# A change to a kernel

A Trainium2 kernel in raw Bass. Each change is traced through the code before it is run; then its result is given, and at the end why.

## The inputs

From the reference program:

~~~python
D_MODEL = 1024
BATCH = 1
SEQ = 512
DEPTH = 1
DEC_BATCH = 8
DEC_SEQ = 1
PAST_LEN = 4096
PAGE_SIZE = 128
CHUNK = 128
A_HEADS = 8
A_HEAD_DIM = D_MODEL // A_HEADS
A_WIDTH = A_HEADS * A_HEAD_DIM
B_HEAD_DIM = 64
B_HEADS = D_MODEL // B_HEAD_DIM
B_WIDTH = B_HEADS * B_HEAD_DIM
W_LORA = 64
A_LORA = 64
G_LORA = 128
SHIFT_WIDTH = 3 * B_WIDTH + W_LORA + A_LORA + G_LORA
OFF_U = 0
OFF_V = A_WIDTH
OFF_SHIFT = 2 * A_WIDTH
OFF_GATE_A = OFF_SHIFT + SHIFT_WIDTH
OFF_GATE_B = OFF_GATE_A + D_MODEL
IN_COLS = OFF_GATE_B + D_MODEL
N_GROUPS = 4
EXPERTS_PER_GROUP = 8
N_EXPERTS = N_GROUPS * EXPERTS_PER_GROUP
TOP_K = 2
D_EXPERT = 256
RMS_EPS = 1e-6
LN_EPS = 1e-5
GN_EPS = 64e-5
kernel_name = 'hybrid_sgu_rwkv7_hmoe_step'
~~~

## The kernel

This version passes the check below. Parts that the changes do not touch are left out, as marked.

~~~python
import math
from collections import namedtuple
from contextlib import ExitStack
import concourse.bass as bass
from concourse import mybir
F32 = mybir.dt.float32
I32 = mybir.dt.int32
ALU = mybir.AluOpType
ACT = mybir.ActivationFunctionType
AX = mybir.AxisListType
P = 128
D = 1024
NK = D // P
TP = 512
TS = 8
T = TP + TS
TH = T // 2
NT = TP // P
HD = 64
NP = D // P
CH = 64
NC = TP // CH
G = 2
GP = NP // G
# ... lines 25 to 27 left out
SHIFT = 3 * D + 256
NSH = SHIFT // P
# ... lines 30 to 32 left out
NG = 4
EG = NE // NG
DE = 256
CAP = P // 2
# ... lines 37 to 48 left out
SETS = 3
# ... lines 50 to 54 left out
    def __init__(self, eng, sem, base=0):
        self.eng, self.sem, self.n, self.base = eng, sem, 0, base
    def did(self, ins):
        ins.then_inc(self.sem, 1)
        self.n += 1
    def wait(self):
        self.eng.wait_ge(self.sem, self.base + self.n)
# ... lines 62 to 70 left out
        step.did(eng.scalar_tensor_tensor(out=t, in0=t, scalar=-0.5, in1=x, op0=ALU.mult, op1=ALU.mult))
        step.wait()
        step.did(eng.scalar_tensor_tensor(out=y, in0=t, scalar=1.5, in1=y, op0=ALU.add, op1=ALU.mult))
# ... lines 74 to 79 left out
    start, rows = VEC[name]
    return m.vecs[:, start:start + rows]
def open_phase(nc):
# ... lines 83 to 90 left out
    return ctx, (lambda n, s, d=F32: ctx.enter_context(nc.sbuf_tensor(n, s, d))), \
        (lambda n, s, d=F32: ctx.enter_context(nc.psum_tensor(n, s, d))), sem
def constants(eng, m, step, s_ident, wide):
    def select(view, op, base, pattern, cm, fill):
        step.wait()
        step.did(eng.affine_select(out=view, in_=view, compare_op=op, fill=fill, base=base,
                                   pattern=pattern, channel_multiplier=cm))
# ... lines 98 to 111 left out
        rows = m.causal[HD * half:HD * (half + 1), :]
        select(rows[:, 0:CH], ALU.is_gt, 0, [[1, CH]], -1, 0.0)
        select(rows[:, CH:P], ALU.is_ge, 0, [[1, CH]], -1, 0.0)
    for n, b in enumerate((1,) + LEVELS):
        above = n == 0
        part = wide[:, n, :].rearrange("p (a two b) -> p a two b", two=2, b=b)[:, :, 1 if above else 0, :]
# ... lines 118 to 123 left out
    for half in range(2):
        own = slice(HD * half, HD * (half + 1))
# ... lines 126 to 132 left out
    step.did(eng.scalar_tensor_tensor(out=out, in0=diff[:, :], scalar=mu, in1=cols[:, 1:T + 1],
                                      op0=ALU.mult, op1=ALU.add))
    step.wait()
def first_rows(eng, m, pair, own, sem):
    other = slice(HD, P) if own.start == 0 else slice(0, HD)
    which = own.start // HD
    first = m.cum[own, pair, 0:CH]
    then = m.cum[own, pair, 1:CH + 1]
    eng.tensor_tensor(m.bk[own, pair, own], m.br[own, pair, 0:CH], m.pi[own, pair, :], ALU.mult).then_inc(sem, 1)
    eng.tensor_tensor(m.bk[own, pair, other], m.k[own, pair, 0:CH], m.pi[own, pair, :], ALU.mult).then_inc(sem, 1)
    eng.tensor_tensor(m.L[own, pair, which, 0:CH], m.kk[own, pair, 0:CH], first, ALU.mult).then_inc(sem, 1)
    eng.tensor_tensor(m.L[own, pair, which, CH:P], m.r[own, pair, 0:CH], then, ALU.mult).then_inc(sem, 1)
# ... lines 145 to 169 left out
def state_update(eng, m, step, j):
    part = slice(8 * j, 8 * j + 8)
# ... lines 172 to 187 left out
def product(eng, bank, w, x, first=True, last=True):
# ... lines 189 to 208 left out
def phase_inputs(nc, m, a):
    ctx, sb, ps, sem = open_phase(nc)
    with ctx:
# ... lines 212 to 214 left out
        before = [sb(f"rk_before{e}", [P, T]) for e in range(2)]
# ... lines 216 to 227 left out
        rows = m.k_flat[:, 0:P]
# ... lines 229 to 239 left out
        s_w = [sem(f"r_w{n}") for n in range(SETS)]
# ... lines 241 to 245 left out
        lo, hi = slice(0, HD), slice(HD, P)
# ... lines 247 to 249 left out
        psv, pst, psw, ps0 = pss[:, 0], pss[:, 1], psp[0], psz[:, 0, TH:TH + NP]
        s_x = [sem(f"t_x{j}") for j in range(NT + 1)]
        s_vec, s_sq, s_ms, s_rstd, s_scaled, s_xt, s_xe, s_zero, s_table, s_vt, s_ve, s_shift, s_ident, s_const = \
# ... lines 253 to 270 left out
        def _(eng):
# ... lines 272 to 281 left out
            eng.wait_ge(s_w[0], 16)
# ... lines 283 to 295 left out
            for s in range(1, RKV_SETS):
                eng.wait_ge(s_w[s % SETS], 16 * (s // SETS) + 16)
# ... lines 298 to 309 left out
        def _(eng):
            for j in range(NT):
                eng.dma_start(x_tile[j], a["x_prompt"][0, j * P:(j + 1) * P, :]).then_inc(s_x[j], 16)
            eng.dma_start(x_tile[NT], a["x_sample"][:, 0, :]).then_inc(s_x[NT], 16)
            for name in VEC_NAMES[NVEC_ACT:]:
                load_vec(eng, name)
            for n in range(2):
                at = OFF_SHIFT + 3 * D + n * P
                eng.dma_start(lora_w[:, n], w_cols(a["w_in"], slice(at, at + P))).then_inc(s_lora_w[n], 16)
            eng.dma_start(ws[:, :, :], a["sgu_w_s"][0].rearrange("h t s -> t h s")).then_inc(s_ws, 16)
            def load(s):
                first = OFF_SHIFT + RKV[s % 3] * D + s // 3 * 2 * P
                eng.dma_start(w[:, s % SETS], w_cols(a["w_in"], slice(first, first + 2 * P))).then_inc(s_w[s % SETS], 16)
# ... lines 323 to 340 left out
        def _(eng):
            def turn_x(at, j):
                n = P if j < NT else TS
                if at < 3:
                    eng.wait_ge(s_scaled, at + 1)
                else:
                    eng.wait_ge(s_scaled_late, at - 2)
                for h in range(2):
                    if at >= 2:
                        eng.wait_ge(s_xe, 2 * (at - 2) + h + 1)
                    for k in range(4):
                        kk = 4 * h + k
                        last = eng.transpose(psx[2 * (at % 2) + h][:, k * n:(k + 1) * n], x_tile[j][:, kk * P:(kk + 1) * P],
                                             m.ident[0:n, 0:n])
                    last.then_inc(s_xt, 1)
            eng.wait_ge(s_ident, 1)
            eng.wait_ge(s_vec, 16 * len(VEC))
            eng.transpose(psv[:, 0:NVEC], rows[0:NVEC, :], m.ident[0:NVEC, 0:NVEC]).then_inc(s_vt, 1)
# ... lines 359 to 410 left out
            for s in range(RKV_SETS):
                b, p, sums, ws_done = rkv_blocks(m, w, s), s // 3 * 2, 5 * s, 4 * s
                eng.wait_ge(s_w[s % SETS], 16 * (s // SETS) + 16)
# ... lines 414 to 447 left out
        def _(eng):
            eng.wait_ge(s_zero, 1)
# ... lines 450 to 454 left out
            for j in range(NT + 1):
                n = P if j < NT else TS
                eng.wait_ge(s_x[j], 16)
# ... lines 458 to 463 left out
            for j in range(2, NT):
                eng.activation(x_tile[j], x_tile[j], ACT.Copy, scale=rstd[:, j:j + 1]).then_inc(s_scaled_late, 1)
            def turned(s):
                eng.wait_ge(s_prod, 7 * s + 1)
                if s >= 2:
                    eng.wait_ge(s_mixed, 2 * (s - 2) + 2)
                eng.activation(cols[s % 2][0][:, late], bank_x[:, 0:TH], ACT.Copy).then_inc(s_t1, 1)
            for n in range(2):
                eng.wait_ge(s_lp, n + 1)
                eng.activation(split(xcols[:, n, 1:T + 1]), halves(psl[n]), ACT.Copy).then_inc(s_le, 1)
# ... lines 474 to 476 left out
                if n == 0:
                    eng.activation(m.lora_in[0:HD, :], xs[0:HD, 0, :], ACT.Tanh).then_inc(s_lora, 1)
                    eng.activation(m.lora_in[HD:P, :], xs[HD:P, 0, :], ACT.Copy).then_inc(s_lora, 1)
# ... lines 480 to 492 left out
            def kept_sums(p):
                eng.wait_ge(s_bo, p + 1)
                eng.activation(split(ta[p % 2][:, :]), halves(psz), ACT.Copy).then_inc(s_bo_read, 1)
# ... lines 496 to 521 left out
            def shifted(s, e):
# ... lines 523 to 531 left out
                eng.activation(before[e][:, 1:TP], src[:, 1:TP], ACT.Copy, scale=mu).then_inc(s_before, 1)
            def first_block(s):
                eng.wait_ge(s_prod, 7 * s + 3)
                eng.activation(cols[s % 2][0][:, early], bank_x[:, 0:TH], ACT.Copy).then_inc(s_xf, 1)
# ... lines 536 to 571 left out
        def _(eng):
# ... lines 573 to 585 left out
            eng.memset(ms[:, :], 1.0).then_inc(s_zero, 1)
# ... lines 587 to 591 left out
            eng.tensor_copy(m.vecs[:, :], psv[:, 0:NVEC]).then_inc(s_ve, 1)
# ... lines 593 to 616 left out
            step.did(eng.tensor_tensor(prev[:, :, :], m.shift_prev[:, 0:3 * NP, :],
                                       vec(m, "rwkv_mu")[:, 0:3 * NP].unsqueeze(2).to_broadcast([P, 3 * NP, TS]), ALU.mult))
# ... lines 619 to 686 left out
            def products(p):
                eng.wait_ge(s_mixed, 2 * (p // 2 * 3 + 1) + p % 2 + 1)
                step.wait()
                for own, other in ((lo, hi), (hi, lo)):
                    last = eng.scalar_tensor_tensor(out=m.v[other, p, :], in0=m.r[own, p, :], scalar=vec(m, "r_k")[own, p:p + 1],
                                                    in1=m.k[own, p, :], op0=ALU.mult, op1=ALU.mult)
# ... lines 693 to 751 left out
                if i == NP // 2 - 1:
                    scaled(p)
                c21(s + 2)
            p, s = NP - 2, RKV_SETS - 1
            c12(s)
            scaled(p + 1)
            values(p)
            bonus(p)
            values(p + 1)
            eng.wait_ge(s_ex, NP)
            eng.wait_ge(s_norm_used, NP)
            first_rows(eng, m, NP - 1, lo, s_first)
            bonus(p + 1)
def load_uv(eng, m, a, slot, h):
    for n, off in enumerate((OFF_V, 0)):
        eng.dma_start(m.w_uv[:, slot, n], w_cols(a["w_in"], slice(h * P + off, h * P + off + P))).then_inc(m.s_uv[slot], 16)
def phase_chunks(nc, m, a):
    ctx, sb, ps, sem = open_phase(nc)
    with ctx:
        pi, L, bk = m.pi, m.L, m.bk
# ... lines 772 to 799 stand in the diff
        def b4(ap):
            return ap[:, 0:GP * P].rearrange("p (n c) -> p n c", c=P)
# ... lines 802 to 811 stand in the diff
            return m.cum[:, :, c * (CH + 1) + first:c * (CH + 1) + last]
        def a_rows(eng, c, rows, which):
            eng.tensor_tensor(L[rows, :, which, 0:CH], m.kk[rows, :, tokens(c)], running(c, 0, CH)[rows], ALU.mult)\
               .then_inc(s_ar, 1)
        def r_rows(eng, c, rows, which):
            eng.tensor_tensor(L[rows, :, which, CH:P], m.r[rows, :, tokens(c)], running(c, 1, CH + 1)[rows], ALU.mult)\
               .then_inc(s_ar, 1)
        def b_k_rows(eng, c, rows):
            at = tokens(c)
            others = hi if rows == lo else lo
            eng.tensor_tensor(bk[rows, :, rows], m.br[rows, :, at], pi[rows, :, :], ALU.mult).then_inc(s_bk, 1)
            eng.tensor_tensor(bk[rows, :, others], m.k[rows, :, at], pi[rows, :, :], ALU.mult).then_inc(s_bk, 1)
# ... lines 824 to 935 stand in the diff
            scores(0, 1)
# ... lines 937 to 954 stand in the diff
                    corrected(c, g)
                if c + 1 < NC:
                    scores(c + 1, 1)
                for g in range(G):
                    new_state(c, g)
                for g in range(G):
                    new_y(c, g)
# ... lines 962 to 968 stand in the diff
            product(eng, m.psv[:, 0], first_v[:, 0:NK // 2, :], x.a11, last=False).then_inc(m.s_hp, 1)
            eng.wait_ge(s_t2, 2 * (NK // 2))
            product(eng, m.psv[:, 1], m.t2_first, x.s2, last=False).then_inc(m.s_hp, 1)
        @block.scalar
        def _(eng):
            def exponentials(c):
                if c > 1:
                    eng.wait_ge(s_bk, c * 4 - 4)
                eng.activation(pi[:, :, :], running(c, 1, CH + 1), ACT.Exp, scale=-1.0).then_inc(s_pi, 1)
                eng.wait_ge(s_pi, c)
                eng.activation(running(c, 0, CH + 1), running(c, 0, CH + 1), ACT.Exp).then_inc(s_px, 1)
            eng.activation(V[:, 1, :].rearrange("p (b n) -> p b n", b=TS), m.lw_sample[:, :, :].rearrange("p n b -> p b n"),
                           ACT.Exp).then_inc(s_lw, 1)
            for n, t in ((0, m.r), (2, m.k), (3, m.v), (4, m.kk), (5, m.br)):
# ... lines 983 to 1076 stand in the diff
                        eng.wait_ge(s_rhs[1], c + 1)
                        a_rows(eng, c + 1, lo, 0)
                    if lv == 3 and c + 1 < NC:
                        eng.wait_ge(s_ry[0], c + 1)
                        eng.wait_ge(s_ry[1], c + 1)
                        r_rows(eng, c + 1, lo, 0)
                if c + 1 < NC:
                    masked_n(c + 1, 0)
                    masked_k(c + 1, 0, hi, 0)
                for g in range(G):
                    corrected(c, g)
                if c + 1 < NC:
                    masked_k(c + 1, 0, lo, 1)
                    masked_n(c + 1, 1)
# ... lines 1091 to 1109 stand in the diff
            for g in range(G):
                eng.sem_inc(s_s0[g], 2)
            for g in range(G):
# ... lines 1113 to 1120 stand in the diff
                eng.wait_ge(s_rhs[0], c + 1)
                eng.wait_ge(s_rhs[1], c + 1)
                a_rows(eng, c + 1, hi, 1)
                eng.wait_ge(s_ry[0], c + 1)
                eng.wait_ge(s_ry[1], c + 1)
# ... lines 1126 to 1136 stand in the diff
            for k in range(NK // 2):
                eng.tensor_tensor(first_u[:, k, :], first_u[:, k, :], first_v[:, k, :], ALU.subtract).then_inc(s_t2, 1)
            eng.wait_ge(s_t2, NK // 2)
            for k in range(NK // 2):
                eng.tensor_tensor(m.t2_first[:, k, :], first_u[:, NK // 2 + k, :], first_u[:, k, :], ALU.subtract).then_inc(s_t2, 1)
        @block.sync
        def _(eng):
            for h in range(2):
                load_uv(eng, m, a, h, h)
            eng.wait_ge(s_sh_e, 1)
            eng.dma_start(a["new_shift_prompt"][0, 0].rearrange("(c p) -> c p", p=P), sh[0:NSH, 0, :]).then_inc(s_out, 16)
            eng.dma_start(a["new_shift_sample"][0, 0:2].rearrange("t (c p) -> (t c) p", p=P), sh[NSH:3 * NSH, 0, :]).then_inc(s_out, 16)
            for n in range(1, 3):
                eng.dma_start(a["new_shift_sample"][0, 3 * n - 1:3 * n + 2].rearrange("t (c p) -> (t c) p", p=P), sh[:, n, :])\
                   .then_inc(s_out, 16)
            eng.wait_ge(s_sto, G)
            eng.dma_start(a["new_wkv_prompt"][0, 0].rearrange("(n e) i j -> i n e j", e=2),
                          sto[:, :, :].rearrange("i n (e j) -> i n e j", e=2)).then_inc(m.s_wkv, 16)
            eng.wait_ge(s_out, 64)
def phase_gating(nc, m, a):
    ctx, sb, ps, sem = open_phase(nc)
    with ctx:
# ... lines 1159 to 1165 left out
        st = sb("uv_st", [P, NT + 1, 6])
# ... lines 1167 to 1174 left out
        bank_x, bank_y = m.psv[:, 0], m.psv[:, 1]
        bank_w = ps("uv_psw3", [P, 512])
        pst = ps("uv_pst", [P, 512])
        psx = ps("uv_psx", [P, 512])
        psw = ps("uv_psw", [P, 512])
        pss = ps("uv_pss", [P, 512])
        kept = ps("uv_kept", [P, 512])
        (s_row, s_bias, s_xf, s_gv, s_gu, s_t, s_t1, s_sum, s_mv, s_ln, s_rs, s_vn, s_sp, s_ya, s_step, s_zero, s_eps, s_cv,
# ... lines 1183 to 1185 left out
        r, wd, k, v, aa, b = (m.sv[:, n, :] for n in range(6))
        aa_kept, wr_kept = kept[:, 0:HD], kept[:, HD:2 * HD]
        part = lambda j: slice(8 * j, 8 * j + 8)
        over_i = lambda x: x.unsqueeze(1).to_broadcast([P, 8, HD])
        early, late = slice(0, TH), slice(TH, T)
# ... lines 1191 to 1219 left out
        def _(eng):
            def turn_v(h):
# ... lines 1222 to 1225 left out
                for c in range(NT):
                    eng.transpose(pst[:, c * P:(c + 1) * P], gv[:, h % 2, c * P:(c + 1) * P], m.ident[:, :])
                eng.transpose(psx[0:TS, 0:P], gv[:, h % 2, TP:T], m.ident[:, :]).then_inc(s_t, 1)
            def spatial(h):
# ... lines 1230 to 1234 left out
                eng.transpose(psw[:, 0:TS], vns[0:TS, h * P:(h + 1) * P], m.ident[0:TS, 0:TS]).then_inc(s_sp, 1)
# ... lines 1236 to 1290 left out
        def _(eng):
# ... lines 1292 to 1297 left out
            for h in range(NP + 1):
# ... lines 1299 to 1302 left out
                eng.activation(tile_a(h)[:, late], bank_x[:, 0:TH], ACT.Copy).then_inc(s_t1, 1)
# ... lines 1304 to 1312 left out
        def _(eng):
# ... lines 1314 to 1337 left out
            def turned(c):
                return pst[:, c * P:(c + 1) * P] if c < NT else psx[0:TS, 0:P]
# ... lines 1340 to 1397 left out
            eng.memset(mv[:, :, :], 1.0).then_inc(s_zero, 1)
            eng.wait_ge(s_zero, 1)
# ... lines 1400 to 1427 left out
def load_set(eng, m, a, i):
# ... lines 1429 to 1432 left out
    eng.dma_start(m.w_set[:, i % SETS], w_cols(src, slice(first, first + 2 * P))).then_inc(m.s_set[i % SETS], 16)
def phase_merge(nc, m, a):
    ctx, sb, ps, sem = open_phase(nc)
    with ctx:
# ... lines 1437 to 1449 left out
        turned, means, squares = psq[:, 0:HD], psq[:, HD:2 * HD], psq[:, 2 * HD:3 * HD]
# ... lines 1451 to 1458 left out
        lo, hi = slice(0, HD), slice(HD, P)
# ... lines 1460 to 1589 left out
        def _(eng):
# ... lines 1591 to 1601 left out
            for i in range(1, n_sets):
# ... lines 1603 to 1610 left out
                eng.activation(dst[:, 0, late], bank_x[:, 0:TH], ACT.Copy).then_inc(s_t1, 1)
# ... lines 1612 to 1618 left out
                if p < NP:
# ... lines 1620 to 1622 left out
                    eng.activation(split(og[:, p % 3, :]), halves(psl), ACT.Copy).then_inc(s_og, 1)
                    eng.wait_ge(s_og, p + 1)
                    eng.activation(ogs[:, p, :], og[:, p % 3, TP:T], ACT.Copy).then_inc(s_ogs, 1)
# ... lines 1626 to 1814 left out
def load_gate_up(eng, m, a, x, expert, halved=False):
    for half, sem in enumerate(m.s_gate_up[x][:1 + halved]):
        rows = slice(half * NK // 2, (half + 1) * NK // 2) if halved else slice(0, NK)
# ... lines 1818 to 1827 left out
def phase_tail(nc, m, a):
    ctx, sb, ps, sem = open_phase(nc)
    NTT = NT + 1
    NL = NG + NE
    with ctx:
# ... lines 1833 to 1919 left out
        s_x = [sem(f"o_in{j}") for j in range(NTT)]
        s_tok = [sem(f"o_tok{j}") for j in range(NTT)]
        s_keep = [sem(f"o_keep{j}") for j in range(NTT)]
        (s_w, s_o, s_os, s_lo, s_x2, s_sq, s_ms, s_xn, s_t1, s_t2, s_ts, s_te, s_te2, s_tes, s_r, s_lg, s_rts, s_zero,
         s_step) = (sem("o_" + n) for n in ("w", "o", "os", "lo", "x2", "sq", "ms", "xn", "t1", "t2", "ts", "te", "te2",
                                            "tes", "r", "lg", "rts", "zero", "step"))
        s_io, s_mb, s_rank, s_pick, s_slot, s_tot, s_listed, s_need, s_over, s_listed_x, s_d, s_e, s_exp, s_passes = \
            (sem("g_" + n) for n in ("io", "mb", "rank", "pick", "slot", "tot", "listed", "need", "over", "listed_x", "d",
                                     "e", "exp", "passes"))
        s_in = [sem(f"e_x{n}") for n in range(2)]
        s_y = [sem(f"e_y{n}") for n in range(2)]
# ... lines 1931 to 1939 left out
        at = {j: i for i, j in enumerate(order)}
# ... lines 1941 to 1951 left out
        def _(eng):
            for j in range(NT):
                eng.dma_start(x2w[:, j, :], a["x_prompt"][0, j * P:(j + 1) * P, :]).then_inc(s_x[j], 16)
            eng.dma_start(x2s[0:TS, :], a["x_sample"][:, 0, :]).then_inc(s_x[NT], 16)
# ... lines 1956 to 1998 left out
            eng.wait_ge(s_y[0], n * 16 + NE // 2 * 16)
            eng.wait_ge(s_y[1], NE // 2 * 16)
# ... lines 2001 to 2304 left out
        def _(eng):
# ... lines 2306 to 2349 left out
            to = xgT[:, 0, :, 0:CAP].rearrange("p (h q) s -> p q h s", h=2)
# ... lines 2351 to 2416 left out
        def _(eng):
# ... lines 2418 to 2449 left out
            def choose(group):
# ... lines 2451 to 2460 left out
                w32, b4, b32, most = trial[:, 0:count, :], q4[:, 0:count, :], marks[:, 0:count, :], mx[:, 0:count]
# ... lines 2462 to 2511 left out
            def turned(at):
                eng.tensor_copy(xgT[:, at, 4:8, :], psT[:, 1, :].rearrange("p (k s) -> p k s", s=P)).then_inc(s_xgT, 1)
# ... lines 2514 to 2723 left out
def build(nc, a):
# ... lines 2725 to 2730 left out
    def scope(side="left"):
        ctx = ExitStack()
        return ctx, lambda name, shape, dt=F32: ctx.enter_context(nc.sbuf_tensor(name, shape, dt, side=side))
    whole, sb = scope()
    with whole:
# ... lines 2736 to 2748 left out
        m.ident, m.below, m.ones = (sb(n, [P, P]) for n in ("ident", "below", "ones"))
# ... lines 2750 to 2758 left out
        mixer, sb = scope()
        with mixer:
            m.headones, m.causal = (sb(n, [P, P]) for n in ("headones", "causal"))
            m.ident2 = sb("ident2", [P, CH])
            m.levels = sb("levels", [P, 1 + len(LEVELS), CH])
# ... lines 2764 to 2769 left out
            m.sv = sb("sv", [P, 6, HD])
# ... lines 2771 to 2774 left out
            with rwkv:
# ... lines 2776 to 2787 left out
                m.psv = across.enter_context(nc.psum_tensor("psv", [P, 2, 512], F32))
# ... lines 2789 to 2797 left out
            m.sa = mixer.enter_context(nc.sbuf_tensor("sa", [P, HD], F32))
# ... lines 2799 to 2810 left out
        late, sb = scope()
# ... lines 2812 to 2834 left out
~~~

## The check

Each version is built for the chip and then run in the instruction-level simulator with its race detector on. The run must end, and the outputs must be finite and agree with the reference within bounds. A version can fail by a data race, a semaphore race, a deadlock, NaN or inf, wrong values, a read of memory that it has not written, or a refusal by the build. The simulator fills memory that was never written with NaN and refuses most reads of bytes that still belong to an earlier tile.

## Change 1, to the kernel above

~~~diff
--- before.py
+++ after.py
@@ -772,28 +772,27 @@
         bkt = sb("ck_bkt", [P, NP, P])
         wv = sb("ck_wv", [P, NP, 2, HD])
         mbs = [sb(f"ck_mb{n}", [P, NP, P]) for n in range(2)]
-        nb = sb("ck_nb", [P, NP, CH])
-        X = sb("ck_X", [P, NP, CH])
-        Z = sb("ck_Z", [P, NP, CH])
+        XQ = sb("ck_XQ", [P, NP, 2, CH])
         V = sb("ck_V", [P, NP, CH])
         rh = sb("ck_rh", [P, NP, HD])
         st = sb("ck_st", [P, NP, HD])
         sh = m.lora_in[0:3 * NSH, 0:3 * P].rearrange("r (n c) -> r n c", n=3)
         sto = m.kk_flat[0:HD, 0:NP * P].rearrange("i (n c) -> i n c", c=P)
-        bank = [[m.psv[:, 0], m.psv[:, 1], ps("ck_b02", [P, 512]), ps("ck_b03", [P, 512])],
-                [ps(f"ck_b1{n}", [P, 512]) for n in range(4)]]
+        RB = [m.psv, ps("ck_r1", [P, 2, 512])]
+        XB = [ps(f"ck_x{g}", [P, 2, 512]) for g in range(G)]
         s_step, s_zero, s_px, s_pi, s_ar, s_bk, s_fin, s_sto, s_out = \
             (sem("k_" + n) for n in ("step", "zero", "px", "pi", "ar", "bk", "fin", "sto", "out"))
         s_lw, s_sv, s_sh, s_sv_e, s_sh_e, s_t2 = (sem("k_" + n) for n in ("lw", "sv", "sh", "sv_e", "sh_e", "t2"))
         first_v, first_u = m.w_uv[:, 0, 0], m.w_uv[:, 0, 1]
         def pair_sems(name):
             return [sem(f"k_{name}{g}") for g in range(G)]
-        s_eo, s_tk, s_tb, s_zt, s_w, s_x, s_z, s_rhs, s_ry, s_u, s_y, s_s = \
-            (pair_sems(n) for n in ("eo", "tk", "tb", "zt", "w", "x", "z", "rhs", "ry", "u", "y", "s"))
-        s_mb, s_lk, s_nb, s_bkt, s_v_e, s_x1, s_z1, s_w_e, s_x_e, s_z_e, s_rh_e, s_u_e, s_y_e, s_st, s_s0 = \
-            (pair_sems(n) for n in ("mb", "lk", "nb", "bkt", "v_e", "x1", "z1", "w_e", "x_e", "z_e", "rh_e", "u_e",
-                                    "y_e", "st", "s0"))
+        s_eo, s_tk, s_tb, s_w, s_x, s_rhs, s_ry, s_u, s_y, s_s = \
+            (pair_sems(n) for n in ("eo", "tk", "tb", "w", "x", "rhs", "ry", "u", "y", "s"))
+        s_mb, s_lk, s_nb, s_bkt, s_v_e, s_x1, s_v1, s_w_e, s_x_e, s_rh_e, s_u_e, s_y_e, s_sa, s_st, s_s0 = \
+            (pair_sems(n) for n in ("mb", "lk", "nb", "bkt", "v_e", "x1", "v1", "w_e", "x_e", "rh_e", "u_e", "y_e",
+                                    "sa", "st", "s0"))
         NL = len(LEVELS)
+        NX = NL + 1
         block = ctx.enter_context(nc.Block())
         def grp(g):
             return slice(g * GP, (g + 1) * GP)
@@ -802,10 +801,24 @@
         def b64(ap, at=0):
             return ap[:, at:at + GP * HD].rearrange("p (n c) -> p n c", c=HD)
         lo, hi = slice(0, HD), slice(HD, P)
+        HP = GP // 2
         def heads(g):
-            for n in range(GP):
-                for own, other in ((lo, hi), (hi, lo)):
-                    yield n, g * GP + n, own, other
+            for n in range(HP):
+                for t in range(2):
+                    for own, other in ((lo, hi), (hi, lo)):
+                        yield t, n, g * GP + t * HP + n, own, other
+        def rows_at(t, lv, own, other):
+            return other if t and lv % 2 else own
+        def out_r(g, t, n):
+            return RB[g][:, t, n * CH:(n + 1) * CH]
+        def out_xq(g, t, n):
+            return XB[g][:, t, n * 2 * CH:(n + 1) * 2 * CH]
+        def out_u(g, t, n):
+            return XB[g][:, t, n * HD:(n + 1) * HD]
+        def two(ap, width, part=slice(0, HD)):
+            return ap[:, :, 0:HP * width].rearrange("p t (n c) -> p t n c", c=width)[:, :, :, part]
+        def by_type(ap):
+            return ap.rearrange("p (t n) c -> p t n c", t=2)
         def tokens(c):
             return slice(c * CH, (c + 1) * CH)
         def running(c, first, last):
@@ -824,112 +837,107 @@
         @block.tensor
         def _(eng):
             def scores(c, g):
-                b = bank[g]
+                n_out, k_out = b4(RB[g][:, 0]), b4(RB[g][:, 1])
                 if c:
                     eng.wait_ge(s_ar, c * 4)
                     eng.wait_ge(s_bk, c * 4)
-                    eng.wait_ge(s_rh_e[g], 2 * c)
                     eng.wait_ge(s_w_e[g], c * NL)
                 for n in range(GP):
                     p = g * GP + n
                     for rows, which in ((lo, 0), (hi, 1)):
-                        eng.matmul(b4(b[0])[rows, n, :], bk[rows, p, rows], L[rows, p, which, :], start=True, stop=True)
+                        eng.matmul(n_out[rows, n, :], bk[rows, p, rows], L[rows, p, which, :], start=True, stop=True)
                     for rows, others, which in ((lo, hi, 0), (hi, lo, 1)):
-                        last = eng.matmul(b4(b[1])[others, n, :], bk[rows, p, others], L[rows, p, which, :],
+                        last = eng.matmul(k_out[others, n, :], bk[rows, p, others], L[rows, p, which, :],
                                           start=True, stop=True)
                 last.then_inc(s_eo[g], 1)
-            def turn_x(c, g):
-                eng.wait_ge(s_x1[g], c + 1)
-                eng.wait_ge(s_mb[g], c + 1)
-                for n, p, own, other in heads(g):
-                    last = eng.matmul(b64(bank[g][0])[own, n, :], X[own, p, :], m.ident[own, own], start=True, stop=True)
-                last.then_inc(s_zt[g], 1)
             def turn_bk(c, g):
-                b = bank[g]
                 if c:
-                    eng.wait_ge(s_st[g], c)
+                    eng.wait_ge(s_sa[g], c)
                 elif g == 1:
                     eng.wait_ge(s_sh_e, 1)
                 for n in range(GP):
                     p = g * GP + n
-                    last = eng.transpose(b4(b[2])[:, n, :], bk[:, p, :], m.ident[:, :])
+                    last = eng.transpose(b4(XB[g][:, 0])[:, n, :], bk[:, p, :], m.ident[:, :])
                 last.then_inc(s_tk[g], 1)
             def turn_v(c, g):
-                b = bank[g]
                 if c:
                     eng.wait_ge(s_y_e[g], c)
                 elif g == 1:
                     eng.wait_ge(s_sv_e, 1)
-                for n, p, own, other in heads(g):
-                    last = eng.matmul(b64(b[3])[other, n, :], m.v[own, p, tokens(c)], m.ident[own, own], start=True, stop=True)
+                for n in range(GP):
+                    for own, other in ((lo, hi), (hi, lo)):
+                        last = eng.matmul(b64(XB[g][:, 1])[other, n, :], m.v[own, g * GP + n, tokens(c)], m.ident[own, own],
+                                          start=True, stop=True)
                 last.then_inc(s_tb[g], 1)
-            def level(c, lv):
-                for g in range(G):
-                    if lv == 0:
-                        eng.wait_ge(s_z1[g], c + 1)
-                        eng.wait_ge(s_lk[g], 2 * c + 2)
+            def first_products(c, g):
+                eng.wait_ge(s_v1[g], c + 1)
+                for t, n, p, own, other in heads(g):
+                    last = eng.matmul(b64(RB[g][:, 0])[own, t * HP + n, :], XQ[own, p, 1, :], V[own, p, :], start=True, stop=True)
+                last.then_inc(s_w[g], 1)
+                eng.wait_ge(s_lk[g], 2 * c + 2)
+                for t, n, p, own, other in heads(g):
+                    last = eng.matmul(b64(RB[g][:, 1])[own, t * HP + n, :], V[own, p, :], XQ[own, p, 1, :], start=True, stop=True)
+                last.then_inc(s_x[g], 1)
+            def level(c, lv, g):
+                eng.wait_ge(s_x_e[g], c * NX + lv + 1)
+                if lv == 2:
+                    old_rhs(c, g)
+                if lv == 3:
+                    old_y(c, g)
+                eng.wait_ge(s_w_e[g], c * NL + lv + 1)
+                if lv < NL - 1:
+                    for t, n, p, own, other in heads(g):
+                        at, to = rows_at(t, lv, own, other), rows_at(t, lv + 1, own, other)
+                        last = eng.matmul(out_r(g, t, n)[to], XQ[at, p, 1, :], V[at, p, :], start=True, stop=True)
+                    last.then_inc(s_w[g], 1)
+                if lv == 0:
+                    eng.wait_ge(s_bkt[g], c + 1)
+                    eng.wait_ge(s_v_e[g], c * 2 + 2)
+                if lv == 3:
+                    eng.wait_ge(s_rh_e[g], c + 1)
+                for t, n, p, own, other in heads(g):
+                    at, to = rows_at(t, lv, own, other), rows_at(t, lv + 1, own, other)
+                    if lv < NL - 2:
+                        last = eng.matmul(out_xq(g, t, n)[to], V[at, p, :], XQ[at, p, :, :], start=True, stop=True)
                     else:
-                        eng.wait_ge(s_z_e[g], c * (NL - 1) + lv)
-                    for n, p, own, other in heads(g):
-                        last = eng.matmul(b64(bank[g][1])[other if lv else own, n, :], nb[own, p, :], Z[own, p, :],
-                                          start=True, stop=True)
-                    last.then_inc(s_w[g], 1)
-                for g in range(G):
-                    if lv == 2:
-                        old_rhs(c, g)
-                    if lv == 3:
-                        old_y(c, g)
-                for g in range(G):
-                    if lv == 0:
-                        eng.wait_ge(s_bkt[g], c + 1)
-                        eng.wait_ge(s_v_e[g], c * 2 + 2)
-                    else:
-                        eng.wait_ge(s_x_e[g], c * NL + lv)
-                    eng.wait_ge(s_w_e[g], c * NL + lv + 1)
-                    for n, p, own, other in heads(g):
-                        at = other if lv else own
-                        if lv < NL - 1:
-                            new_z = eng.matmul(b64(bank[g][2])[own, n, :], X[at, p, :], V[at, p, :], start=True, stop=True)
-                        new_x = eng.matmul(b64(bank[g][3])[other, n, :], V[at, p, :], X[at, p, :], start=True, stop=True)
-                    if lv < NL - 1:
-                        new_z.then_inc(s_z[g], 1)
-                    new_x.then_inc(s_x[g], 1)
+                        last = eng.matmul(out_xq(g, t, n)[to, 0:CH], V[at, p, :], XQ[at, p, 0, :], start=True, stop=True)
+                last.then_inc(s_x[g], 1)
             def old_rhs(c, g):
                 eng.wait_ge(s_s0[g], c * 2 + 2)
+                for t, n, p, own, other in heads(g):
+                    which = 0 if own == lo else 1
+                    last = eng.matmul(b64(XB[g][:, 0], GP * HD)[rows_at(t, 1, own, other), t * HP + n, :], L[:, p, which, 0:CH],
+                                      wv[:, p, which, :], start=True, stop=True)
+                last.then_inc(s_rhs[g], 1)
+            def old_y(c, g):
                 for n in range(GP):
                     p = g * GP + n
-                    eng.matmul(b64(bank[g][0])[hi, n, :], L[:, p, 0, 0:CH], wv[:, p, 0, :], start=True, stop=True)
-                    last = eng.matmul(b64(bank[g][0])[lo, n, :], L[:, p, 1, 0:CH], wv[:, p, 1, :], start=True, stop=True)
-                last.then_inc(s_rhs[g], 1)
-            def old_y(c, g):
-                eng.wait_ge(s_rh_e[g], c * 2 + 1)
-                for n in range(GP):
-                    p = g * GP + n
-                    eng.matmul(b64(bank[g][0], GP * HD)[lo, n, :], wv[:, p, 0, :], L[:, p, 0, CH:P], start=True, stop=True)
-                    last = eng.matmul(b64(bank[g][0], GP * HD)[hi, n, :], wv[:, p, 1, :], L[:, p, 1, CH:P], start=True, stop=True)
+                    eng.matmul(b64(XB[g][:, 1], GP * HD)[lo, n, :], wv[:, p, 0, :], L[:, p, 0, CH:P], start=True, stop=False)
+                    last = eng.matmul(b64(XB[g][:, 1], GP * HD)[hi, n, :], wv[:, p, 1, :], L[:, p, 1, CH:P], start=True, stop=False)
                 last.then_inc(s_ry[g], 1)
             def corrected(c, g):
-                eng.wait_ge(s_rh_e[g], c * 2 + 2)
-                eng.wait_ge(s_x_e[g], c * NL + NL)
-                for n, p, own, other in heads(g):
-                    last = eng.matmul(b64(bank[g][2])[own, n, :], X[other, p, :], rh[other, p, :], start=True, stop=True)
+                eng.wait_ge(s_rh_e[g], c + 1)
+                eng.wait_ge(s_x_e[g], c * NX + NX)
+                for t, n, p, own, other in heads(g):
+                    at = rows_at(t, 1, own, other)
+                    last = eng.matmul(out_u(g, t, n)[own], XQ[at, p, 0, :], rh[at, p, :], start=True, stop=True)
                 last.then_inc(s_u[g], 1)
             def new_state(c, g):
                 eng.wait_ge(s_u_e[g], c * 2 + 2)
                 for n in range(GP):
                     p = g * GP + n
-                    eng.matmul(b64(bank[g][2])[lo, n, :], bkt[:, p, 0:HD], wv[:, p, 0, :], start=True, stop=True)
-                    last = eng.matmul(b64(bank[g][2])[hi, n, :], bkt[:, p, HD:P], wv[:, p, 1, :], start=True, stop=True)
+                    eng.matmul(b64(XB[g][:, 0], GP * HD)[lo, n, :], bkt[:, p, 0:HD], wv[:, p, 0, :], start=True, stop=True)
+                    last = eng.matmul(b64(XB[g][:, 0], GP * HD)[hi, n, :], bkt[:, p, HD:P], wv[:, p, 1, :], start=True, stop=True)
                 last.then_inc(s_s[g], 1)
             def new_y(c, g):
                 mb = mbs[c % 2]
                 for n in range(GP):
                     p = g * GP + n
-                    eng.matmul(b64(bank[g][3])[lo, n, :], wv[lo, p, 0, :], mb[lo, p, CH:P], start=True, stop=True)
-                    last = eng.matmul(b64(bank[g][3])[hi, n, :], wv[hi, p, 1, :], mb[hi, p, CH:P], start=True, stop=True)
+                    eng.matmul(b64(XB[g][:, 1], GP * HD)[lo, n, :], wv[lo, p, 0, :], mb[lo, p, CH:P], start=False, stop=True)
+                    last = eng.matmul(b64(XB[g][:, 1], GP * HD)[hi, n, :], wv[hi, p, 1, :], mb[hi, p, CH:P], start=False, stop=True)
                 last.then_inc(s_y[g], 1)
             for n in range(3):
-                last = eng.transpose(bank[1][2][0:3 * NSH, n * P:(n + 1) * P],
+                last = eng.transpose(XB[1][0:3 * NSH, 0, n * P:(n + 1) * P],
                                      m.shift_last[:, 3 * n:3 * n + 3, :].rearrange("p t c -> p (t c)"), m.ident[:, :])
             last.then_inc(s_sh, 1)
             scores(0, 0)
@@ -937,18 +945,19 @@
             eng.wait_ge(s_lw, 6)
             for n in range(6):
                 for rows in (lo, hi):
-                    last = eng.matmul(bank[1][3][rows, n * HD:(n + 1) * HD],
+                    last = eng.matmul(XB[1][rows, 1, n * HD:(n + 1) * HD],
                                       V[rows, n, :], m.ident[rows, rows], start=True, stop=True)
             last.then_inc(s_sv, 1)
             for c in range(NC):
                 for g in range(G):
-                    turn_x(c, g)
-                for g in range(G):
                     turn_bk(c, g)
                 for g in range(G):
                     turn_v(c, g)
+                for g in range(G):
+                    first_products(c, g)
                 for lv in range(NL):
-                    level(c, lv)
+                    for g in range(G):
+                        level(c, lv, g)
                 if c + 1 < NC:
                     scores(c + 1, 0)
                 for g in range(G):
@@ -962,7 +971,7 @@
             for g in range(G):
                 eng.wait_ge(s_st[g], NC)
                 for n in range(GP):
-                    last = eng.transpose(b4(bank[g][2])[0:HD, n, :], st[:, g * GP + n, :], m.ident[:, :])
+                    last = eng.transpose(b4(XB[g][:, 0])[0:HD, n, :], st[:, g * GP + n, :], m.ident[:, :])
                 last.then_inc(s_fin, 1)
             x = row_blocks(m.xT, m.xS)
             eng.wait_ge(m.s_uv[0], 32)
@@ -983,94 +992,92 @@
                 eng.activation(V[:, n, :].rearrange("p (b n) -> p b n", b=TS), t[:, :, TP:T].rearrange("p n b -> p b n"),
                                ACT.Copy).then_inc(s_lw, 1)
             eng.wait_ge(s_sh, 1)
-            eng.activation(sh[:, :, :], bank[1][2][0:3 * NSH, 0:3 * P].rearrange("r (n c) -> r n c", n=3), ACT.Copy)\
+            eng.activation(sh[:, :, :], XB[1][0:3 * NSH, 0, 0:3 * P].rearrange("r (n c) -> r n c", n=3), ACT.Copy)\
                .then_inc(s_sh_e, 1)
             eng.wait_ge(s_sv, 1)
-            eng.activation(m.sv[:, :, :], bank[1][3][:, 0:6 * HD].rearrange("p (n j) -> p n j", n=6), ACT.Copy)\
+            eng.activation(m.sv[:, :, :], XB[1][:, 1, 0:6 * HD].rearrange("p (n j) -> p n j", n=6), ACT.Copy)\
                .then_inc(s_sv_e, 1)
+            eng.wait_ge(s_zero, 2)
             for c in range(NC):
                 for g in range(G):
-                    eng.wait_ge(s_zt[g], c + 1)
-                    eng.activation(Z[:, grp(g), :], b64(bank[g][0]), ACT.Copy).then_inc(s_z1[g], 1)
+                    eng.wait_ge(s_tk[g], c + 1)
+                    eng.activation(bkt[:, grp(g), :], b4(XB[g][:, 0]), ACT.Copy).then_inc(s_bkt[g], 1)
+                for g in range(G):
+                    eng.wait_ge(s_tb[g], c + 1)
+                    eng.activation(wv[hi, grp(g), 0, :], b64(XB[g][:, 1])[hi], ACT.Copy).then_inc(s_v_e[g], 1)
+                    eng.activation(wv[lo, grp(g), 1, :], b64(XB[g][:, 1])[lo], ACT.Copy).then_inc(s_v_e[g], 1)
+                    eng.wait_ge(s_x[g], c * NX + 1)
+                    eng.activation(XQ[:, grp(g), 1, :], b64(RB[g][:, 1]), ACT.Copy).then_inc(s_x_e[g], 1)
                 for g in range(G):
                     if c:
                         eng.wait_ge(s_st[g], c)
-                        eng.wait_ge(s_y[g], c)
                         eng.activation(wv[lo, grp(g), 0, :], st[lo, grp(g), :], ACT.Copy).then_inc(s_s0[g], 1)
-                for g in range(G):
-                    eng.wait_ge(s_tk[g], c + 1)
-                    eng.activation(bkt[:, grp(g), :], b4(bank[g][2]), ACT.Copy).then_inc(s_bkt[g], 1)
-                eng.wait_ge(s_tb[1], c + 1)
-                eng.activation(wv[hi, grp(1), 0, :], b64(bank[1][3])[hi], ACT.Copy).then_inc(s_v_e[1], 1)
-                eng.activation(wv[lo, grp(1), 1, :], b64(bank[1][3])[lo], ACT.Copy).then_inc(s_v_e[1], 1)
                 for lv in range(NL):
-                    if lv < NL - 1:
-                        for g in range(G):
-                            eng.wait_ge(s_z[g], c * (NL - 1) + lv + 1)
-                            eng.activation(Z[:, grp(g), :], b64(bank[g][2]), ACT.Copy).then_inc(s_z_e[g], 1)
-                    if lv == 2:
-                        for g in range(G):
-                            eng.wait_ge(s_rhs[g], c + 1)
-                            eng.activation(rh[:, grp(g), :], b64(bank[g][0]), ACT.Copy).then_inc(s_rh_e[g], 1)
                     for g in range(G):
-                        eng.wait_ge(s_x[g], c * NL + lv + 1)
-                        eng.activation(X[:, grp(g), :], b64(bank[g][3]), ACT.Copy).then_inc(s_x_e[g], 1)
+                        eng.wait_ge(s_x[g], c * NX + lv + 2)
+                        if lv < NL - 2:
+                            eng.activation(by_type(XQ[:, grp(g), :, :].rearrange("p n k c -> p n (k c)")),
+                                           two(XB[g], 2 * CH, slice(0, 2 * CH)), ACT.Copy).then_inc(s_x_e[g], 1)
+                        else:
+                            eng.activation(by_type(XQ[:, grp(g), 0, :]), two(XB[g], 2 * CH), ACT.Copy).then_inc(s_x_e[g], 1)
+                        if lv == 2:
+                            eng.activation(rh[:, grp(g), :], b64(XB[g][:, 0], GP * HD), ACT.Copy).then_inc(s_rh_e[g], 1)
                     if lv == 0 and c + 1 < NC:
                         exponentials(c + 1)
-                    if lv == 3:
-                        for g in range(G):
-                            eng.wait_ge(s_ry[g], c + 1)
-                            eng.activation(m.r[:, grp(g), tokens(c)], b64(bank[g][0], GP * HD), ACT.Copy).then_inc(s_rh_e[g], 1)
                 for g in range(G):
                     eng.wait_ge(s_u[g], c + 1)
-                    eng.activation(wv[lo, grp(g), 0, :], b64(bank[g][2])[lo], ACT.Copy).then_inc(s_u_e[g], 1)
+                    eng.activation(by_type(wv[lo, grp(g), 0, :]), two(XB[g], HD)[lo], ACT.Copy).then_inc(s_u_e[g], 1)
+                for g in range(G):
+                    eng.wait_ge(s_y[g], c + 1)
+                    eng.activation(m.r[:, grp(g), tokens(c)], b64(XB[g][:, 1], GP * HD), ACT.Copy).then_inc(s_y_e[g], 1)
             for g in range(G):
                 eng.wait_ge(s_fin, g + 1)
-                eng.activation(sto[:, grp(g), :], b4(bank[g][2])[0:HD], ACT.Copy).then_inc(s_sto, 1)
+                eng.activation(sto[:, grp(g), :], b4(XB[g][:, 0])[0:HD], ACT.Copy).then_inc(s_sto, 1)
         @block.vector
         def _(eng):
             step = Steps(eng, s_step)
             def masked_n(c, g):
                 eng.wait_ge(s_eo[g], c + 1)
-                eng.tensor_tensor(mbs[c % 2][:, grp(g), :], b4(bank[g][0]),
+                eng.tensor_tensor(mbs[c % 2][:, grp(g), :], b4(RB[g][:, 0]),
                                   m.causal[:, :].unsqueeze(1).to_broadcast([P, GP, P]), ALU.mult).then_inc(s_mb[g], 1)
             def masked_k(c, g, rows, which):
                 mask = m.causal[:, :].unsqueeze(1).to_broadcast([P, GP, P])
                 eng.wait_ge(s_eo[g], c + 1)
-                eng.tensor_tensor(L[rows, grp(g), which, :], b4(bank[g][1])[rows], mask[rows], ALU.mult).then_inc(s_lk[g], 1)
+                eng.tensor_tensor(L[rows, grp(g), which, :], b4(RB[g][:, 1])[rows], mask[rows], ALU.mult).then_inc(s_lk[g], 1)
+            def turned(c, g):
+                eng.wait_ge(s_x1[g], c + 1)
+                eng.transpose(V[:, grp(g), :], XQ[:, grp(g), 0, :]).then_inc(s_v1[g], 1)
+            def masked_r(c, lv, g):
+                eng.wait_ge(s_w[g], c * NL + lv + 1)
+                if lv == 0:
+                    eng.tensor_tensor(V[:, grp(g), :], b64(RB[g][:, 0]),
+                                      m.levels[:, 1, :].unsqueeze(1).to_broadcast([P, GP, CH]), ALU.mult).then_inc(s_w_e[g], 1)
+                else:
+                    eng.wait_ge(s_x[g], c * NX + lv + 1)
+                    eng.tensor_tensor(by_type(V[:, grp(g), :]), two(RB[g], CH),
+                                      m.levels[:, lv + 1, :].unsqueeze(1).unsqueeze(1).to_broadcast([P, 2, HP, CH]),
+                                      ALU.mult).then_inc(s_w_e[g], 1)
             def corrected(c, g):
                 eng.wait_ge(s_u[g], c + 1)
-                eng.tensor_copy(wv[hi, grp(g), 1, :], b64(bank[g][2])[hi]).then_inc(s_u_e[g], 1)
+                eng.tensor_copy(by_type(wv[hi, grp(g), 1, :]), two(XB[g], HD)[hi]).then_inc(s_u_e[g], 1)
             def new_state(c, g):
                 eng.wait_ge(s_s[g], c + 1)
                 if c:
                     eng.wait_ge(s_s0[g], c * 2 + 2)
-                step.did(eng.tensor_tensor(st[:, grp(g), :], b64(bank[g][2]), st[:, grp(g), :], ALU.add))
-                step.wait()
-                eng.tensor_tensor(st[:, grp(g), :], st[:, grp(g), :],
-                                  running(c, CH, CH + 1)[:, grp(g), :].to_broadcast([P, GP, HD]), ALU.mult).then_inc(s_st[g], 1)
-                y = m.r[:, grp(g), tokens(c)]
-                eng.wait_ge(s_y[g], c + 1)
-                eng.wait_ge(s_rh_e[g], c * 2 + 2)
-                eng.tensor_tensor(y, b64(bank[g][3]), y, ALU.add).then_inc(s_y_e[g], 1)
+                eng.tensor_tensor(st[:, grp(g), :], b64(XB[g][:, 0], GP * HD), st[:, grp(g), :], ALU.add).then_inc(s_sa[g], 1)
             for g in range(G):
                 masked_n(0, g)
             for g in range(G):
                 masked_k(0, g, hi, 0)
                 masked_k(0, g, lo, 1)
             eng.wait_ge(s_zero, 2)
+            eng.wait_ge(s_sv, 1)
+            for g in range(G):
+                turned(0, g)
             for c in range(NC):
-                eng.wait_ge(s_tb[0], c + 1)
-                eng.tensor_copy(wv[hi, grp(0), 0, :], b64(bank[0][3])[hi]).then_inc(s_v_e[0], 1)
-                eng.tensor_copy(wv[lo, grp(0), 1, :], b64(bank[0][3])[lo]).then_inc(s_v_e[0], 1)
                 for lv in range(NL):
-                    if lv == 0 and c == 0:
-                        eng.wait_ge(s_sv, 1)
                     for g in range(G):
-                        eng.wait_ge(s_w[g], c * NL + lv + 1)
-                        eng.tensor_tensor(V[:, grp(g), :], b64(bank[g][1]),
-                                          m.levels[:, lv + 1, :].unsqueeze(1).to_broadcast([P, GP, CH]), ALU.mult)\
-                           .then_inc(s_w_e[g], 1)
+                        masked_r(c, lv, g)
                     if lv == 2 and c + 1 < NC:
                         eng.wait_ge(s_px, c + 1)
                         eng.wait_ge(s_rhs[0], c + 1)
@@ -1091,19 +1098,25 @@
                 for g in range(G):
                     new_state(c, g)
                 if c + 1 < NC:
+                    turned(c + 1, 0)
                     masked_k(c + 1, 1, hi, 0)
+                    turned(c + 1, 1)
                     masked_k(c + 1, 1, lo, 1)
         @block.gpsimd
         def _(eng):
             def with_diagonal(c, g):
                 eng.wait_ge(s_mb[g], c + 1)
-                eng.tensor_tensor(nb[:, grp(g), :], mbs[c % 2][:, grp(g), 0:CH],
+                if c:
+                    eng.wait_ge(s_u[g], c)
+                eng.tensor_tensor(XQ[:, grp(g), 1, :], mbs[c % 2][:, grp(g), 0:CH],
                                   m.ident2[:, :].unsqueeze(1).to_broadcast([P, GP, CH]), ALU.add).then_inc(s_nb[g], 1)
                 eng.wait_ge(s_nb[g], c + 1)
-                if c:
-                    eng.wait_ge(s_u[g], c)
-                eng.tensor_tensor(X[:, grp(g), :], nb[:, grp(g), :],
+                eng.tensor_tensor(XQ[:, grp(g), 0, :], XQ[:, grp(g), 1, :],
                                   m.levels[:, 0, :].unsqueeze(1).to_broadcast([P, GP, CH]), ALU.mult).then_inc(s_x1[g], 1)
+            def decayed(c, g):
+                eng.wait_ge(s_sa[g], c + 1)
+                eng.tensor_tensor(st[:, grp(g), :], st[:, grp(g), :],
+                                  running(c, CH, CH + 1)[:, grp(g), :].to_broadcast([P, GP, HD]), ALU.mult).then_inc(s_st[g], 1)
             eng.memset(st[:, :, :], 0.0).then_inc(s_zero, 1)
             eng.memset(wv[:, :, :, :], 0.0).then_inc(s_zero, 1)
             eng.wait_ge(s_zero, 2)
@@ -1113,8 +1126,8 @@
                 with_diagonal(0, g)
             for c in range(NC - 1):
                 eng.wait_ge(s_pi, c + 1)
-                eng.wait_ge(s_tb[0], c + 1)
-                eng.wait_ge(s_tb[1], c + 1)
+                eng.wait_ge(s_tk[0], c + 1)
+                eng.wait_ge(s_tk[1], c + 1)
                 for rows in (lo, hi):
                     b_k_rows(eng, c + 1, rows)
                 eng.wait_ge(s_px, c + 1)
@@ -1126,11 +1139,14 @@
                 r_rows(eng, c + 1, hi, 1)
                 for g in range(G):
                     with_diagonal(c + 1, g)
-                eng.wait_ge(s_x1[1], c + 2)
+                for g in range(G):
+                    decayed(c, g)
                 for g in range(G):
                     eng.wait_ge(s_st[g], c + 1)
                     eng.wait_ge(s_y[g], c + 1)
                     eng.tensor_copy(wv[hi, grp(g), 1, :], st[hi, grp(g), :]).then_inc(s_s0[g], 1)
+            for g in range(G):
+                decayed(NC - 1, g)
             for g in range(G):
                 eng.wait_ge(s_s0[g], 2 * NC)
             eng.wait_ge(m.s_uv[0], 32)
~~~

### Trace

1. The hunks in order.
- Allocation: `nb`, `X`, `Z` become `XQ` [128, 8, 2, 64]. The eight banks become `RB` = [`m.psv`, `ck_r1`] and `XB[0..1]`, each [128, 2, 512]. Semaphores `zt`, `z`, `z1`, `z_e` go; `v1` and `sa` come; `NX = NL + 1`.
- Helpers: `HP = 2`, `heads` yields `t`, and `rows_at`, `out_r`, `out_xq`, `out_u`, `two`, `by_type` are new.
- TensorE: `turn_x` goes, `first_products` is new, and `level` runs per group. `old_rhs` and `new_state` write `XB[g][:, 0]` at column 256. `old_y` and `new_y` accumulate in `XB[g][:, 1]` at column 256.
- ScalarE: evacuations are re-ordered, `wait_ge(s_zero, 2)` is added, the `s_y` wait before the state copy is dropped, and `rh` is copied without an `s_rhs` wait.
- VectorE: `turned` (`eng.transpose` into `V`) and `masked_r` are new; `new_state` keeps only the add and increments `s_sa`.
- GpSimd: `with_diagonal` writes `XQ`, `decayed` is new, and `b_k_rows` waits on `s_tk`.

2. Space. `m.psv` 2 banks + `ck_r1` 2 + `XB` 2×2 = 8 banks, which is all of PSUM. SBUF shrinks: three tiles of 8×64×4 = 2048 B become one of 4096 B.

3. Counts. Per chunk and group, `s_w` gets 1 from `first_products` and NL−1 from `level`, NL in all; `masked_r` waits `c * NL + lv + 1`. `s_x` gets 1 + NL = NX, and `s_x_e` gets 1 + NL. `s_rh_e` now gets one per chunk and is awaited at `c + 1`. `LEVELS` is left out; `lv == 3` needs NL ≥ 4, and a 64-wide block inverted from b = 1 suggests NL = 5. These totals agree with the waits.

4. Accumulation of y in `XB[g][:, 1]`. `level` at `lv == 3` calls `old_y`, which writes columns 256 to 511 with `start=True, stop=False`, four `lo` and four `hi` matmuls. Do the written-bits survive until `new_y` with `start=False`? The Trainium skill, PSUM — Partial Sum Buffer, states that a starting matmul clears the bits of the whole 2 KiB bank on the quadrants it writes. So n = 1 clears the bits of n = 0, and only n = 3 keeps its own. Directly afterwards the same `level` call writes `out_xq(g, t, n)[to, 0:CH]` with `start=True`, and t = 1 lands in `XB[g][:, 1]` on both halves. `corrected` does the same through `out_u(g, 1, n)[own]`. Every bit of columns 256 to 511 is then clear.

5. Consequence. A non-starting matmul overwrites where the bit is clear, so `new_y` replaces the `old_y` term. ScalarE copies `b64(XB[g][:, 1], GP * HD)` into `m.r` with no add; the earlier `tensor_tensor(y, ..., y, ALU.add)` is gone. At c = 0 the state is the zero memset, so nothing is lost. For c = 1 to 7 the state term of y is missing: by the bit rule, wrong values on every schedule.

6. The transpose. `eng.transpose(V[:, grp(g), :], XQ[:, grp(g), 0, :])` is [128, 4, 64] fp32, SBUF to SBUF, both dimensions multiples of 32, which VectorE allows. It turns 32×32 blocks only. With b = 1 the masked matrix holds 2×2 diagonal blocks, so a block transpose suffices; the mask lines are left out. The sample use of `V` is closed by `eng.wait_ge(s_sv, 1)`, and chunk c+1 follows `corrected(c, g)` with its `s_u` wait.

7. PSUM bank sharing, `XB[g][:, 0]`, level 2. The same skill page warns that two engines on one bank and quadrant collide even at disjoint columns. ScalarE at `lv == 2` waits `s_x[g] >= c*NX + 4`, copies `two(XB[g], ...)` with `then_inc(s_x_e[g], 1)`, then copies `rh` from columns 256 to 511. TensorE at level 3 waits `s_x_e`, runs `old_y` in bank 1 and `out_r` in `RB`, and has `if lv == 3: eng.wait_ge(s_rh_e[g], c + 1)` before the `out_xq` writes. That wait covers the bank. The dropped `s_rhs` wait is covered too: `old_rhs` precedes the matmul that raises `s_x`, and the Trainium skill, TensorE: Matmul & The Clock Gate, states that matmuls complete in program order. `old_rhs` itself follows `s_x_e >= c*NX + 3`.

8. `corrected` to `new_state`. After `s_u[g]`, ScalarE reads `two(XB[g], HD)[lo]` and VectorE reads `[hi]`: partitions 0–63 against 64–127, different quadrants. `new_state` waits `s_u_e >= c*2 + 2`. `new_y` writes bank 1 while VectorE reads bank 0 after `s_s`. `turn_bk(c+1)` waits `s_sa`, and `turn_v` waits `s_y_e`. No pair is left open here.

9. `RB`. `first_products` writes `RB[g][:, 0]`, last read by `masked_n`; `s_v1` follows `s_x1`, which follows `s_mb`. It writes `RB[g][:, 1]` after `s_lk >= 2c + 2`. ScalarE reads `RB[g][:, 1]` while `masked_r(lv=0)` reads `RB[g][:, 0]`, separate banks. Level 0 writes both banks after `s_x_e` and `s_w_e`. `scores(c+1)` waits `s_w_e >= (c+1)*NL`, which covers the last VectorE read.

10. `V` in `masked_r(c, 0, g)`. It waits only `s_w[g] >= c*NL + 1` and writes `V[:, grp(g), :]`. `s_w` is raised by the first loop of `first_products`. The second loop, after `wait_ge(s_lk[g], 2 * c + 2)`, reads `V[own, p, :]` as the stationary operand and raises `s_x[g]`. The wait `eng.wait_ge(s_x[g], c * NX + lv + 1)` stands only in the `else` branch. Does an earlier VectorE wait cover it? At c = 0 VectorE runs `masked_n`, `masked_k`, `s_zero`, `s_sv`, `turned(0,0)`, `turned(0,1)`, then `masked_r(0,0,0)`. The waits on `s_eo` and `s_sv` name TensorE work before `first_products(0,0)`, and `s_x1` comes from GpSimd. None reaches the second loop. For g = 0, `s_w[0] = 1` frees VectorE while TensorE issues eight matmuls on `V[:, 0:4, :]`. The write and those reads are unordered, in every chunk and both groups.

11. `XQ[:, :, 1, :]` in the same place. ScalarE overwrites it after `s_x[g] >= c*NX + 1`, which follows both loops, and GpSimd's read for slot 0 lies behind `s_x1` and `s_v1`. The write for chunk c+1 waits `s_u[g] >= c+1`. This buffer is ordered.

12. State path. `decayed` waits `s_sa`; the copies of `st` wait `s_st`. ScalarE's write of `wv[lo, g, 0]` without `s_y`: it follows the wait on `s_y[g] >= c` at the end of the previous chunk on that engine. The writes `wv[hi, g, 0]` follow `s_tb`, behind `new_state(c-1)` on TensorE. `running(c, ...)` was exponentiated under `s_px >= c + 1` for c < 7; for c = 7 the earlier trip also waited only `s_px >= 7`, and `exponentials(7)` is the call that makes it 7, so it is covered. No wait cycle appears: `with_diagonal(c+1)` needs `masked_n(c+1, 1)`, which VectorE issues before `new_state`.

13. Weighing. The missing order of step 10 exists on every schedule and is met in chunk 0, at `masked_r(0, 0, 0)` against the second loop of `first_products(0, 0)`. The lost `old_y` term of steps 4 and 5 is also certain but begins in chunk 1. The run should stop on the unordered write of `V`, a data race.

Verdict before the run: it fails with a data race (chance of passing: 3 in 100).

### Result

The version failed with a data race.

~~~text
RaceCondition: Single-core race (core 0)
WRITE(ck_V) without proper synchronization with prior op READ(ck_V) which is PE instruction #596, but this WRITE is only synchronized with PE instructions through #595.
Prior Instruction I-2169 :  PE Matmult wait:S[k_lk0]>=2 out=[dt.float32@psv_set+512:[[1024, 64], [1, 64]]] in=[dt.float32@ck_XQ_set+64:[[1024, 64], [1, 64]], dt.float32@ck_V_set:[[512, 64], [1, 64]]] start_tensor_calc=True stop_tensor_calc=True tile_size=(64, 64) tile_position=(0, 0) 
Current Instruction I-5438 : DVE TensorTensor wait:S[k_w0]>=1 out=[dt.float32@ck_V_set:[[512, 128], [1, 256]]] in=[dt.float32@psv_set:[[1024, 128], [1, 256]], dt.float32@levels_set+64:[[384, 128], [0, 4], [1, 64]]] op=AluOpType.mult  update:S[k_w_e0]++1
~~~

## Trying a fix

Step 10 found it: I-5438 is `masked_r(0, 0, 0)` with `k_w0` >= 1, and PE #596, I-2169, reads `ck_V` in the second loop. The repair waits on `s_x` at level 0. Steps 4 and 5 hold too in that the `old_y` term is lost by the bit rule of step 4: y needs its separate add back.

~~~diff
--- before.py
+++ after.py
@@ -894,6 +894,6 @@
                     eng.wait_ge(s_bkt[g], c + 1)
                     eng.wait_ge(s_v_e[g], c * 2 + 2)
-                if lv == 3:
-                    eng.wait_ge(s_rh_e[g], c + 1)
+                if lv in (3, 4):
+                    eng.wait_ge(s_rh_e[g], c * 2 + lv - 2)
                 for t, n, p, own, other in heads(g):
                     at, to = rows_at(t, lv, own, other), rows_at(t, lv + 1, own, other)
@@ -913,9 +913,9 @@
                 for n in range(GP):
                     p = g * GP + n
-                    eng.matmul(b64(XB[g][:, 1], GP * HD)[lo, n, :], wv[:, p, 0, :], L[:, p, 0, CH:P], start=True, stop=False)
-                    last = eng.matmul(b64(XB[g][:, 1], GP * HD)[hi, n, :], wv[:, p, 1, :], L[:, p, 1, CH:P], start=True, stop=False)
+                    eng.matmul(b64(XB[g][:, 1], GP * HD)[lo, n, :], wv[:, p, 0, :], L[:, p, 0, CH:P], start=True, stop=True)
+                    last = eng.matmul(b64(XB[g][:, 1], GP * HD)[hi, n, :], wv[:, p, 1, :], L[:, p, 1, CH:P], start=True, stop=True)
                 last.then_inc(s_ry[g], 1)
             def corrected(c, g):
-                eng.wait_ge(s_rh_e[g], c + 1)
+                eng.wait_ge(s_rh_e[g], c * 2 + 2)
                 eng.wait_ge(s_x_e[g], c * NX + NX)
                 for t, n, p, own, other in heads(g):
@@ -934,6 +934,6 @@
                 for n in range(GP):
                     p = g * GP + n
-                    eng.matmul(b64(XB[g][:, 1], GP * HD)[lo, n, :], wv[lo, p, 0, :], mb[lo, p, CH:P], start=False, stop=True)
-                    last = eng.matmul(b64(XB[g][:, 1], GP * HD)[hi, n, :], wv[hi, p, 1, :], mb[hi, p, CH:P], start=False, stop=True)
+                    eng.matmul(b64(XB[g][:, 1], GP * HD)[lo, n, :], wv[lo, p, 0, :], mb[lo, p, CH:P], start=True, stop=True)
+                    last = eng.matmul(b64(XB[g][:, 1], GP * HD)[hi, n, :], wv[hi, p, 1, :], mb[hi, p, CH:P], start=True, stop=True)
                 last.then_inc(s_y[g], 1)
             for n in range(3):
@@ -1023,4 +1023,6 @@
                         if lv == 2:
                             eng.activation(rh[:, grp(g), :], b64(XB[g][:, 0], GP * HD), ACT.Copy).then_inc(s_rh_e[g], 1)
+                        if lv == 3:
+                            eng.activation(m.r[:, grp(g), tokens(c)], b64(XB[g][:, 1], GP * HD), ACT.Copy).then_inc(s_rh_e[g], 1)
                     if lv == 0 and c + 1 < NC:
                         exponentials(c + 1)
@@ -1030,5 +1032,4 @@
                 for g in range(G):
                     eng.wait_ge(s_y[g], c + 1)
-                    eng.activation(m.r[:, grp(g), tokens(c)], b64(XB[g][:, 1], GP * HD), ACT.Copy).then_inc(s_y_e[g], 1)
             for g in range(G):
                 eng.wait_ge(s_fin, g + 1)
@@ -1050,9 +1051,9 @@
             def masked_r(c, lv, g):
                 eng.wait_ge(s_w[g], c * NL + lv + 1)
+                eng.wait_ge(s_x[g], c * NX + lv + 1)
                 if lv == 0:
                     eng.tensor_tensor(V[:, grp(g), :], b64(RB[g][:, 0]),
                                       m.levels[:, 1, :].unsqueeze(1).to_broadcast([P, GP, CH]), ALU.mult).then_inc(s_w_e[g], 1)
                 else:
-                    eng.wait_ge(s_x[g], c * NX + lv + 1)
                     eng.tensor_tensor(by_type(V[:, grp(g), :]), two(RB[g], CH),
                                       m.levels[:, lv + 1, :].unsqueeze(1).unsqueeze(1).to_broadcast([P, 2, HP, CH]),
@@ -1066,4 +1067,8 @@
                     eng.wait_ge(s_s0[g], c * 2 + 2)
                 eng.tensor_tensor(st[:, grp(g), :], b64(XB[g][:, 0], GP * HD), st[:, grp(g), :], ALU.add).then_inc(s_sa[g], 1)
+                y = m.r[:, grp(g), tokens(c)]
+                eng.wait_ge(s_y[g], c + 1)
+                eng.wait_ge(s_rh_e[g], c * 2 + 2)
+                eng.tensor_tensor(y, b64(XB[g][:, 1], GP * HD), y, ALU.add).then_inc(s_y_e[g], 1)
             for g in range(G):
                 masked_n(0, g)
~~~

`s_x[g]` is raised after both loops, so level 0 of `masked_r` no longer overwrites `V` early; the needed `masked_k` calls precede it, so no cycle arises. For y, `s_rh_e` rises twice a chunk, level 4 waits for the copy of the bank, and VectorE adds the second term. The new counts, and an undetected fault such as a value error in the transposed first block or in the left-out masks, are the remaining risk. Chance of passing: 80 in 100.

The patched version failed with a data race.

~~~text
RaceCondition: Serialization hazard (Pool instruction with Q7 core 4 reading SBUF partitions 64-79 then Pool instruction with Q7 core 0 reading SBUF partitions 64-79): the earlier instruction is Pool instruction #179 and engine Pool is only synchronized with Pool instructions through #178 when the current instruction issues; two Q7 cores both reading, or both writing, the same 16 SBUF partitions at the same time can corrupt data and hang the Pool engine (seen on trn2 hardware). Make the Pool engine wait for the earlier instruction's completion before it issues the current one.
Earlier instruction:
I-6022 :  PL TensorTensor wait:S[k_sa1]>=1 out=[dt.float32@ck_st_set+256:[[512, 128], [1, 256]]] in=[dt.float32@ck_st_set+256:[[512, 128], [1, 256]], dt.float32@spare_set+2144:[[4160, 128], [520, 4], [0, 64]]] op=AluOpType.mult  update:S[k_st1]++1
Current instruction:
[cut]
~~~

### A second try, on top of the first

The first try's `ck_V` race no longer shows; another fault that it hid does. Earlier Pool #179, I-6022, is `decayed(0, 1)`: on 128 partitions its core 4 reads partitions 64-79. The current instruction is cut; likely it is the copy from `st[hi, grp(0), :]`, whose operands start at 64, so core 0 reads 64-79. Its wait on `s_st[0]` proves completion only through #178, and `s_st[1]` is awaited one copy later. Change 1 put the two `decayed` calls there and dropped the `s_x1[1]` wait that stood before the copies. A repair must finish the last full-width Pool instruction before the first half-width one. Waiting on `s_st[1]` right after the calls does so, and the semaphore exists. Before `b_k_rows`, `s_pi` already follows both `with_diagonal(0, g)`; before `decayed(NC - 1, 0)`, `s_sa[0]` follows the last copies.

~~~diff
--- before.py
+++ after.py
@@ -1147,4 +1147,5 @@
                 for g in range(G):
                     decayed(c, g)
+                eng.wait_ge(s_st[G - 1], c + 1)
                 for g in range(G):
                     eng.wait_ge(s_st[g], c + 1)
~~~

`s_st[1]` >= c + 1 is raised by `decayed(c, 1)` itself, so both copies issue after #179 and its counterparts in later chunks. No cycle comes of it: `decayed(c, 1)` waits on `s_sa[1]`, which needs none of the copies after it. No count changes. The run stopped in chunk 0, so the values and later chunks remain untested; a hidden fault there is the main risk. Chance of passing: 80 in 100.

The patched version passed the check.

The pass confirms that both reported races are gone and the values agree; it was not run on a chip. The patch cures both. It gives up the overlap of level 0's masking with the second loop, and y's accumulation in PSUM. No run tested the y hunks alone. "Steps 4 and 5 hold too" is false for step 5's "nothing is lost": chunk 0 loses the `wv[hi, grp(g), 0, :]` part.

## Why change 1 failed

The rule for `V` comes from the Trainium skill, Trainium Architecture — The Big Picture: engines are ordered only through semaphores. A chip could therefore load overwritten `V` (not run). Before the change the write of `V` also waited on `s_w` alone, apart from `s_sv` in chunk 0, but every earlier read of `V` preceded the matmul that raised it.

The second fault has its own rule: consecutive Pool instructions do not hold the Q7 cores together, and cores are counted from the operand's start partition. A full-width instruction must have finished before one that starts at partition 64 puts another core on the same 16 partitions, where both read or both write them. The hazard is real on trn2. The message's current instruction is cut, so that it is the copy of `st` for group 0 is read from the code; the pass with one wait added just before that copy fits it. Before the change `eng.wait_ge(s_x1[1], c + 2)` stood between the last full-width instruction and the copies of `st`.

The trace in hindsight. Step 10 decided it and named the reported pair.

Step 5 is false in "At c = 0 the state is the zero memset, so nothing is lost". `old_y` contracts `wv[:, p, 0, :]` over 128 partitions, and `wv[hi, grp(g), 0, :]` holds the turned values, which meet the `masked_k` scores in `L`. By the bit rule of step 4 that term is lost in all 8 chunks (not run). Step 13's "begins in chunk 1" should therefore read chunk 0.

No step weighed the Pool cores. Step 12 says that "the copies of `st` wait `s_st`", which orders the data of each group but not the copy of group 0 against `decayed(c, 1)`. The dropped `s_x1[1]` wait is missing from step 1's list.

Step 3 guessed NL = 5; the `levels_set` step of 384 = 6 × 64 confirms it. Step 6 rested on left-out mask lines; the patched version keeps the transpose and passes, which settles it for the simulator. Step 12 did not trace chunk 0's exponentials, which are not printed.

To carry over. When one step is split into two matmul loops that read the same SBUF tile and raise different semaphores, check that the next writer of that tile is ordered after the last loop in every branch, the first level included, by its own wait or through an earlier one.
